# A change to a kernel

A Trainium2 kernel in raw Bass. Each change is traced through the code before it is run; then its result is given, and at the end why.

## The inputs

From the reference program:

~~~python
D_MODEL = 2048
BATCH = 1
SEQ = 1024
DEPTH = 1
CHUNK = 64
LEFT_CHUNKS = 8
N_BAND = LEFT_CHUNKS + 1
HEAD_DIM = 128
D_MIX = D_MODEL
D_A = D_MIX // 2
D_B = D_MIX - D_A
H_A = D_A // HEAD_DIM
H_B = D_B // HEAD_DIM
REL_CLIP = 128
H_IDX = 8
D_IDX = 64
TOPK_MAX = 256
Q_BLOCK = 128
D_PLE = 256
ROPE_THETA = 10000.0
LN_EPS = 1e-5
NEG = -1e30
ALPHA = (2.0 * DEPTH) ** 0.25
BETA = (8.0 * DEPTH) ** -0.25
SPLIT_SIZES = (D_A, D_A, D_A, D_A, D_B, HEAD_DIM, HEAD_DIM, D_B, H_IDX * D_IDX, D_IDX, H_IDX)
V_PARTS = (2, 6)
D_IN = sum(SPLIT_SIZES)
SPLIT_IDX = tuple(int(v) for v in np.cumsum(SPLIT_SIZES)[:-1])
kernel_name = 'hybrid_chunk_relpos_dsa_deepnorm'
_drawn_inputs = setup_inputs
def setup_inputs(seed: int = 0) -> dict:
    key = jax.random.key(seed)
    ks = jax.random.split(key, 14)
    f32 = jnp.float32
    x = jax.random.normal(ks[0], (BATCH, SEQ, D_MODEL), f32)
    p = jax.random.normal(ks[1], (DEPTH, BATCH, SEQ, D_PLE), f32)
    start = jax.random.randint(ks[2], (BATCH, 1), 0, 4096, dtype=jnp.int32)
    positions = start + jnp.arange(SEQ, dtype=jnp.int32)[None, :]
    col_scale = jnp.concatenate([jnp.full((n,), BETA if i in V_PARTS else 1.0, f32)
                                 for i, n in enumerate(SPLIT_SIZES)])
    w_in = jax.random.normal(ks[3], (DEPTH, D_MODEL, D_IN), f32) * (D_MODEL ** -0.5) * col_scale
    b_in = 0.01 * jax.random.normal(ks[4], (DEPTH, D_IN), f32)
    rel_bias = 0.2 * jax.random.normal(ks[5], (DEPTH, H_A, 2 * REL_CLIP + 1), f32)
    w_out = jax.random.normal(ks[6], (DEPTH, D_MIX, D_MODEL), f32) * (D_MIX ** -0.5) * BETA
    w_ple = jax.random.normal(ks[7], (DEPTH, D_PLE, D_MODEL), f32) * (D_PLE ** -0.5) * BETA
    w_ple_gate = jax.random.normal(ks[8], (DEPTH, D_MODEL, D_MODEL), f32) * (D_MODEL ** -0.5)
    b_ple_gate = 0.01 * jax.random.normal(ks[9], (DEPTH, D_MODEL), f32)
    ln_g = 1.0 + 0.02 * jax.random.normal(ks[10], (DEPTH, D_MODEL), f32)
    ln_b = 0.01 * jax.random.normal(ks[11], (DEPTH, D_MODEL), f32)
    return {'x': x, 'p': p, 'positions': positions, 'w_in': w_in, 'b_in': b_in, 'rel_bias': rel_bias,
            'w_out': w_out, 'w_ple': w_ple, 'w_ple_gate': w_ple_gate, 'b_ple_gate': b_ple_gate,
            'ln_g': ln_g, 'ln_b': ln_b}
def setup_inputs(seed=0):
    import zlib
    import numpy as np
    out = dict(_drawn_inputs(seed))
    spreads = {}
    factors = {'b_in': 8.0,
     'rel_bias': 8.0,
     'w_out': 3.039,
     'b_ple_gate': 54.87,
     'ln_g': 8.197,
     'ln_b': 16.649}
    for name, (base, spread) in spreads.items():
        noise = np.random.default_rng([zlib.crc32(name.encode()), seed]).standard_normal(out[name].shape)
        drawn = base * np.exp(spread * noise) if base else spread * noise
        out[name] = __import__('jax').numpy.asarray(drawn.astype(out[name].dtype))
    for name, factor in factors.items():
        out[name] = (out[name] * factor).astype(out[name].dtype)
    return out
~~~

## The kernel

This version passes the check below. Parts that the changes do not touch are left out, as marked.

~~~python
from contextlib import ExitStack
import numpy as np
import concourse.bass as bass
from concourse import mybir
F32 = mybir.dt.float32
F32R = mybir.dt.float32r
BF16 = mybir.dt.bfloat16
I32 = mybir.dt.int32
ALU = mybir.AluOpType
ACT = mybir.ActivationFunctionType
P = 128
SEQ = 1024
D_MODEL = 2048
# ... lines 14 to 17 left out
H_A = 8
# ... lines 19 to 29 left out
KT = D_MODEL // P
ST = SEQ // P
HALF = SEQ // 2
COL = 512
# ... lines 34 to 51 left out
class Store:
    def __init__(self, nc, ctx):
        self.nc, self.ctx = nc, ctx
    def sb(self, name, shape, dt=F32):
        return self.ctx.enter_context(self.nc.sbuf_tensor(name, shape, dt))
    def ps(self, name, shape):
        return self.ctx.enter_context(self.nc.psum_tensor(name, shape, F32))
class Chain:
    def __init__(self, eng, sem):
        self.eng, self.sem, self.n, self.base = eng, sem, 0, 0
# ... lines 62 to 71 left out
    def leave(self, count):
        assert self.n == self.per, self.n
# ... lines 74 to 80 left out
def rotary_argument(nc, step, ang, turns, arg, quarter, sign, before=None):
    step(nc.vector.tensor_scalar(turns, ang, 1.0 / (2 * np.pi), quarter, ALU.mult, ALU.add))
    step(nc.vector.tensor_scalar(turns, turns, ROUND, -ROUND, ALU.add, ALU.add))
    if before is not None:
        before()
    step(nc.vector.scalar_tensor_tensor(arg, turns, -TWO_PI_1, ang, ALU.mult, ALU.add))
    step(nc.vector.scalar_tensor_tensor(arg, turns, -TWO_PI_2, arg, ALU.mult, ALU.add))
    step(nc.vector.scalar_tensor_tensor(arg, turns, -TWO_PI_3, arg, ALU.mult, ALU.add))
    if quarter:
        step(nc.vector.tensor_scalar(arg, arg, 0.5 * np.pi, None, ALU.add))
# ... lines 91 to 93 left out
def load_index_phase(nc, block, sem, m, io):
    with ExitStack() as ctx:
        st = Store(nc, ctx)
        RAW, PART = 2, 4
        w_raw = st.sb("iw_raw", [P, RAW, 4, P])
        w_hi = st.sb("iw_hi", [P, PART, 4, P], F32R)
        w_lo = st.sb("iw_lo", [P, PART, 4, P], F32R)
        ki_hi = st.sb("ki_hi", [P, SEQ], F32R)
        ki_lo = st.sb("ki_lo", [P, SEQ], F32R)
        w_idx = st.sb("w_idx", [P, ST, H_IDX])
# ... lines 104 to 110 stand in the diff
        pos, ang, turns, rest = (m.scores[:, n * SEQ:(n + 1) * SEQ] for n in range(4))
        pos_i = rest.bitcast(I32)
        proj = [st.ps(f"i_proj{n}", [P, 2, COL]) for n in range(2)]
        dots = [st.ps(f"i_dots{n}", [P, 2, COL]) for n in range(2)]
        x_ps = [dots[g // 2][:, g % 2, :].rearrange("p (k q) -> p k q", k=4) for g in range(4)]
# ... lines 116 to 122 stand in the diff
        rel_in, rel_ok, rel_out = sem("rel_in"), sem("rel_ok"), sem("rel_out")
        raw_in = [sem("iw_in0"), sem("iw_in1")]
        hi_ok, lo_ok, chunk_used = sem("iw_hi_ok"), sem("iw_lo_ok"), sem("iw_used")
        plain_ok, rope_steps, roped, part_hi, part_lo = (
            sem("i_plain_ok"), sem("i_rope_steps"), sem("i_roped"), sem("i_part_hi"), sem("i_part_lo"))
        ki_both, wi_turned, wi_ok = sem("ki_both"), sem("wi_turned"), sem("wi_ok")
        dots_ok, relu_ok, score_ok, corner_ok = sem("dots_ok"), sem("relu_ok"), sem("score_ok"), sem("corner_ok")
        x_rows = io["x"].rearrange("(t p) d -> t p d", p=P)
        tables = [(m.sin_i, 0.0), (m.cos_i, 0.25)]
        TILES = 5
        cols = [(COL_KW, KW)] + [((COL_QI + t) * P, P) for t in range(4)]
        w_rows = io["w_in"].rearrange("(c k p) n -> c p k n", k=4, p=P)
# ... lines 135 to 140 stand in the diff
        m.index_scored = score_ok, len(steps)
        def parts(t, h):
            at, low, high = slice(h * COL, (h + 1) * COL), slice(0, D_IDX), slice(D_IDX, P)
            if t == 0:
                return [(low, ki_hi[low, at], ki_lo[low, at])]
            return [(low, qi[0][low, at], qi[0][high, at]), (high, qi[1][high, at], qi[1][low, at])]
# ... lines 147 to 155 stand in the diff
                    sp.wait_ge(lo_ok, k - RAW + 1)
                sp.dma_start(w_raw[:, k % RAW, :, 0:n], w_rows[k % 4, :, :, c0:c0 + n]).then_inc(raw_in[k % RAW], 16)
            for s in range(ST):
                x_tile(s)
                if s in (2, 4):
                    w_chunk(s - 2)
                    w_chunk(s - 1)
            for k in range(4, 4 * TILES):
                w_chunk(k)
                if k == 7:
                    sp.wait_ge(part_lo, 2)
                    sp.dma_start(f(ki_hi[D_IDX:P, :]), f(ki_hi[0:D_IDX, :])).then_inc(ki_both, 16)
                    sp.dma_start(f(ki_lo[D_IDX:P, :]), f(ki_lo[0:D_IDX, :])).then_inc(ki_both, 16)
            sp.wait_ge(rel_ok, 1)
            sp.dma_start(io["rel_pad"][:, 0:3 * P - 1], rel[:, 0:3 * P - 1]).then_inc(rel_out, 16)
            sp.wait_ge(rel_out, 16)
            pad = io["rel_pad"]
            sp.dma_start(io["rel_skew"], bass.AP(tensor=pad.tensor, offset=pad.offset + P - 1,
                                                 ap=[[3 * P, H_A], [-1, P], [1, 2 * P]])).then_inc(rel_out, 16)
            sp.wait_ge(rel_out, 32)
        @block.gpsimd
        def _(pool):
            nc.gpsimd.memset(m.ident, 0.0).then_inc(ident_zero, 1)
            pool.wait_ge(ident_zero, 1)
            nc.gpsimd.affine_select(out=m.ident, in_=m.ident, compare_op=ALU.not_equal, fill=1.0, base=0,
                                    pattern=[[-1, P]], channel_multiplier=1).then_inc(ident_ok, 1)
            for k in range(4 * TILES):
                n = cols[k // 4][1]
                pool.wait_ge(hi_ok, k + 1)
                nc.gpsimd.tensor_tensor(w_lo[:, k % PART, :, 0:n], w_raw[:, k % RAW, :, 0:n],
                                        f(w_hi[:, k % PART, :, 0:n]), ALU.subtract).then_inc(lo_ok, 1)
        @block.tensor
# ... lines 188 to 197 stand in the diff
                return matmul3(nc, proj[t % 2][0:n, h, :], w_hi[:, c % PART, k % 4, 0:n], w_lo[:, c % PART, k % 4, 0:n],
                               m.x_hi[:, k, at], m.x_lo[:, k, at], k == 0, k == KT - 1)
            with pe.Fori(0, ST // 4) as i:
                for j in range(2):
                    for g in range(4):
                        turn_group(i * 2 + j, j, 16 * (i + 1), g)
            for n in range(4 * (ST // 2)):
                s, g = ST // 2 + n // 4, n % 4
                turn_group(s, s % 2, 16 * (s // 2 + 1), g)
                if n == 0:
                    pe.wait_ge(x_free, 4 * (ST // 2 + 1))
                if n % 4 == 0:
                    pe.wait_ge(lo_ok, n // 4 + 1)
                product(0, n, 0)
            pe.wait_ge(small_in, 64)
            nc.tensor.transpose(b_ps, b_row[:], m.ident[0:BIAS_COLS, 0:BIAS_COLS]).then_inc(b_turned, 1)
            def dot(n):
                t, hh, b = steps[n]
                if n == 0:
                    pe.wait_ge(ki_both, 32)
# ... lines 218 to 224 stand in the diff
                    pe.wait_ge(part_lo, 2 * t + 4)
# ... lines 226 to 232 stand in the diff
            pe.wait_ge(x_free, 4 * (ST + 1))
            for t in range(TILES):
                if t >= 2:
                    pe.wait_ge(plain_ok, 2 * t - 2)
                if t == 1:
                    pe.wait_ge(b_ok, 1)
                for k in range(KT):
                    c = 4 * t + k // 4
                    for n in range(PER_TILE):
                        if t >= 2 and STEP_AT[n] == k:
                            dot((t - 2) * PER_TILE + n)
# ... lines 244 to 250 left out
                if t == 1:
                    pe.wait_ge(plain_ok, 2)
                    for h in range(2):
                        for j in range(4):
                            last = nc.tensor.transpose(w_ps[:, h, bass.ts(j, H_IDX)], plain[D_IDX:KW, h, bass.ts(j, P)],
                                                       m.ident[D_IDX:KW, D_IDX:KW])
                        last.then_inc(wi_turned, 1)
            for n in range(3 * PER_TILE, 4 * PER_TILE):
                dot(n)
        @block.scalar
        def _(act):
# ... lines 262 to 267 left out
            def x_parts(first, end):
                with act.Fori(first, end) as i:
                    for j in range(2):
                        s = i * 2 + j
                        for g in range(4):
                            act.wait_ge(x_turned, 4 * s + g + 1)
                            nc.scalar.copy(m.x_hi[:, 4 * g:4 * g + 4, bass.ds(s * P, P)], x_ps[g]).then_inc(x_hi_ok, 1)
            def split_hi(k):
                n = cols[k // 4][1]
                act.wait_ge(raw_in[k % RAW], 16 * (k // RAW + 1))
                if k >= PART:
                    act.wait_ge(chunk_used, k - PART + 1)
                nc.scalar.copy(w_hi[:, k % PART, :, 0:n], w_raw[:, k % RAW, :, 0:n]).then_inc(hi_ok, 1)
            def table(n):
                act.wait_ge(rest_ok, n + 1)
                nc.scalar.activation(tables[n][0], rest, ACT.Sin).then_inc(tab_ok, 1)
# ... lines 284 to 292 stand in the diff
            x_parts(ST // 4, ST // 4 + 1)
            split_hi(2)
            split_hi(3)
            x_parts(ST // 4 + 1, ST // 2)
            for t in range(TILES):
# ... lines 298 to 304 stand in the diff
                            if STEP_AT[j] // 4 == c:
                                relu((t - 2) * PER_TILE + j)
                bias = m.kw_bias if t == 0 else m.b_col[:, COL_QI + t - 1:COL_QI + t]
                act.wait_ge(chunk_used, 4 * (t + 1))
                if t < TILES - 1:
                    split_hi(4 * t + 7)
                if t == 0:
                    table(0)
                    table(1)
                if t == 0:
                    act.wait_ge(small_in, 64)
                if t == 1:
                    act.wait_ge(b_ok, 1)
                for h in range(2):
                    if t == 1:
                        act.wait_ge(part_lo, h + 1)
                        act.wait_ge(wi_turned, h + 1)
                    elif t:
                        act.wait_ge(part_lo, 2 * t - 1 + h)
                    nc.scalar.activation(plain[0:n, h, :], proj[t % 2][0:n, h, :], ACT.Identity, bias=bias[0:n, :])
                    for q in range(n // 32):
                        o = q ^ 1
# ... lines 327 to 332 stand in the diff
                        act.wait_ge(dots_ok, (t - 1) * PER_TILE)
                    for rows, hi, _ in parts(t, h):
                        last = nc.scalar.copy(hi, plain[rows, h, :])
                    last.then_inc(part_hi, 1)
            for n in range(3 * PER_TILE, 4 * PER_TILE):
                relu(n)
        @block.vector
        def _(dve):
            dve.sem_inc(x_free, 4)
            with dve.Fori(0, ST // 2) as i:
                for j in range(2):
                    s = i * 2 + j
                    for g in range(4):
                        dve.wait_ge(x_hi_ok, 4 * s + g + 1)
                        part = (slice(None), slice(4 * g, 4 * g + 4), bass.ds(s * P, P))
                        nc.vector.tensor_tensor(m.x_lo[part], x_ps[g], f(m.x_hi[part]), ALU.subtract).then_inc(x_free, 1)
# ... lines 349 to 351 left out
            dve.wait_ge(small_in, 64)
            tc.link(nc.vector.tensor_copy(pos, pos_i))
            tc.link(nc.vector.tensor_scalar(ang, pos, m.rotary[:, 0:1], None, ALU.mult))
            for n, (_, quarter) in enumerate(tables):
                rotary_argument(nc, tc.link, ang, turns, rest, quarter, m.rotary[:, 2:3], (lambda: dve.wait_ge(tab_ok, 1)) if n else None) \
                    .then_inc(rest_ok, 1)
            dve.wait_ge(rel_in, 16)
            nc.vector.tensor_copy(rel[:, 0:P - 1], rel[:, P - 1:P].to_broadcast([H_A, P - 1])).then_inc(rel_ok, 1)
            ch = Chain(dve, rope_steps)
            def score(n):
# ... lines 362 to 368 stand in the diff
                    nc.vector.tensor_scalar(at, d, wi, None, ALU.mult).then_inc(score_ok, 1)
                    return
                dve.wait_ge(score_ok, n if hh else n - PER_TILE + 2)
                nc.vector.scalar_tensor_tensor(at, d, wi, at, ALU.mult, ALU.add).then_inc(score_ok, 1)
            for t in range(TILES):
                r = D_IDX if t == 0 else P
                for h in range(2):
                    at = slice(h * COL, (h + 1) * COL)
                    dve.wait_ge(plain_ok, 2 * t + h + 1)
                    if t == 0 and h == 0:
                        dve.wait_ge(tab_ok, 2)
                    ch.step(nc.vector.tensor_tensor(plain[0:r, h, :], plain[0:r, h, :], m.cos_i[0:r, at], ALU.mult))
                    ch.link(nc.vector.tensor_tensor(swapped[0:r, h, :], swapped[0:r, h, :], m.sin_i[0:r, at], ALU.mult))
                    nc.vector.tensor_tensor(plain[0:r, h, :], plain[0:r, h, :], swapped[0:r, h, :], ALU.add).then_inc(roped, 1)
                    dve.wait_ge(part_hi, 2 * t + h + 1)
                    for rows, hi, lo in parts(t, h):
                        last = nc.vector.tensor_tensor(lo, plain[rows, h, :], f(hi), ALU.subtract)
# ... lines 386 to 391 left out
                if t:
                    for n in range((t - 1) * PER_TILE, t * PER_TILE):
                        score(n)
            for b in range(FIRST_PICKED, ST):
                end = SCORE_AT[b] + (b + 1) * P
                dve.wait_ge(score_ok, 4 * PER_TILE)
                nc.vector.memset(m.scores[0:CHUNK, end - CHUNK:end], NEG).then_inc(corner_ok, 1)
            dve.wait_ge(corner_ok, ST - FIRST_PICKED)
def gate_phase(nc, block, sem, m, io):
    with ExitStack() as ctx:
        st = Store(nc, ctx)
# ... lines 403 to 413 left out
        NP, NG = D_PLE // P, KT
        CH = NP + NG
        BLOCKS = D_MODEL // COL
# ... lines 417 to 431 left out
        def _(sp):
# ... lines 433 to 436 left out
            with sp.Fori(0, BLOCKS) as i:
                for c in range(CH):
                    sp.wait_ge(lo_ok, i * CH + c + 1)
                    rows = io["w_ple"][c * P:(c + 1) * P] if c < NP else io["w_pg"][(c - NP) * P:(c - NP + 1) * P]
                    sp.dma_start(w_raw[:, c % SLOTS, :], rows[:, bass.ds(i * COL, COL)]).then_inc(raw_in[c % SLOTS], 16)
                    if c == SLOTS:
                        sp.wait_ge(bank_free, (i + 1) * ST)
                        sp.dma_start(bias[:], io["b_pg"][bass.ds(i * COL, COL)].partition_broadcast(P)).then_inc(bias_in, 16)
        @block.gpsimd
        def _(pool):
            pool.sem_inc(lo_ok, SLOTS)
            with pool.Fori(0, BLOCKS) as i:
                for c in range(CH):
                    pool.wait_ge(hi_ok, i * CH + c + 1)
                    nc.gpsimd.tensor_tensor(w_lo[:, c % SLOTS, :], w_raw[:, c % SLOTS, :], f(w_hi[:, c % SLOTS, :]),
                                            ALU.subtract).then_inc(lo_ok, 1)
        @block.tensor
        def _(pe):
# ... lines 455 to 461 stand in the diff
                    last = nc.tensor.transpose(bank[s][:, bass.ts(k, P)], p_row[:, s, bass.ts(k, P)], m.ident)
                last.then_inc(p_turned, 1)
            pe.wait_ge(p_lo_ok, ST)
            with pe.Fori(0, BLOCKS) as i:
                for c in range(CH):
                    pe.wait_ge(lo_ok, i * CH + c + 1 + SLOTS)
                    for s in range(ST):
                        at = bass.ts(s, P)
                        if c == 0:
                            pe.wait_ge(bank_free, i * ST + s + 1)
# ... lines 472 to 488 left out
        def _(act):
            def split_hi(i, c):
                c, i = c % CH, i + c // CH
                act.wait_ge(raw_in[c % SLOTS], 16 * (i * (CH // SLOTS) + c // SLOTS + 1))
                old = c - SLOTS
                if old % CH == NP - 1:
                    act.wait_ge(ple_done, (i + old // CH + 1) * ST)
                elif old % CH == CH - 1:
                    if not (isinstance(i, int) and i == 0):
                        act.wait_ge(gate_done, i * ST)
                elif old >= 0 or not (isinstance(i, int) and i == 0):
                    before = (i + old // CH) * len(counted) + counted.index(old % CH) + 1
                    act.wait_ge(chunk_used, before)
                nc.scalar.copy(w_hi[:, c % SLOTS, :], w_raw[:, c % SLOTS, :]).then_inc(hi_ok, 1)
            def column_block(i, last):
                for c in range(CH):
                    if c + 2 < CH or not last:
                        split_hi(i, c + 2)
# ... lines 507 to 512 left out
                for s in range(ST + 1):
# ... lines 514 to 516 left out
                    if s and s % 2 == 0:
                        act.wait_ge(bank_free, i * ST + ST + s)
                        act.dma_start(out_cols[:, s - 2:s, bass.ds(i * COL, COL)], term[:, s - 2:s, :]).then_inc(term_out[s // 2 - 1], 16)
            act.wait_ge(*m.index_scored)
            for s in range(ST):
                act.wait_ge(p_turned, s + 1)
                nc.scalar.copy(pt_hi[:, :, bass.ts(s, P)], bank[s][:, 0:NP * P].rearrange("p (k q) -> p k q", k=NP)) \
                    .then_inc(p_hi_ok, 1)
            split_hi(0, 0)
            split_hi(0, 1)
# ... lines 527 to 531 left out
        def _(dve):
            dve.sem_inc(bank_free, ST)
            for s in range(ST):
                dve.wait_ge(p_hi_ok, s + 1)
                part = (slice(None), slice(None), bass.ts(s, P))
# ... lines 537 to 550 left out
            def column_block(i, pick):
                pick()
                dve.wait_ge(bias_in, 16 * (i + 1))
                for s in range(ST + 1):
                    if s < ST:
                        dve.wait_ge(gate_done, i * ST + s + 1)
                        nc.vector.tensor_tensor(bank[s][:], bank[s][:], bias[:], ALU.add).then_inc(biased, 1)
# ... lines 558 to 600 left out
def heads_phase(nc, block, sem, m, io):
    with ExitStack() as ctx:
        st = Store(nc, ctx)
# ... lines 604 to 622 left out
        proj = m.proj
# ... lines 624 to 627 left out
        v_tiles = lambda v, r: v[:, bass.ts(r, COL)].rearrange("p (t d) -> p t d", d=P)
# ... lines 629 to 647 left out
        A_TURN, B_TURN = 4 * PER, 2 * PER
# ... lines 649 to 658 left out
        def turn_b(j, last=False):
            tiles = [] if last else [("q", COL_QB + 1 + j, True), ("g", COL_GB + 1 + j, False)]
            c0 = (H_A + 1) * A_TURN
            return Turn(tiles, H_A + j, "B", j * B_TURN + c0, j * (B_TURN // SLOTS) + c0 // SLOTS,
# ... lines 663 to 699 left out
        def _(sp):
            sp.wait_ge(*m.masks_done)
            def run(t, more):
                for c in range(PER * len(t.tiles)):
# ... lines 704 to 709 left out
                    sp.dma_start(w_raw[:, c % SLOTS, :, :], w_rows[c % PER, :, :, bass.ds(tile * P, P)]) \
                        .then_inc(raw_in[c % SLOTS], 16)
                    if c == 4 and t.group == "A" and not ropes(t, "q"):
                        h = 0 if t.head is None else t.head + 1
                        wait(sp, band_ok, h)
                        sp.dma_start(toeplitz, io["rel_skew"][bass.ds(h, 1), :, :].rearrange("h p n -> p (h n)")) \
# ... lines 716 to 757 left out
        def _(pe):
            def scores(t, b):
# ... lines 760 to 767 left out
                for c0, c1 in zip(cuts, cuts[1:]):
                    at = slice(first * P + c0 - start, first * P + c1 - start)
                    last = matmul3(nc, s_ps[:, c0:c1], q_hi[:, bass.ts(b, P)], q_lo[:, bass.ts(b, P)], k_hi[:, at], k_lo[:, at],
                                   True, True)
                last.then_inc(s_ok, 1)
            def turn_round(t, rnd, src_tiles):
                wait(pe, turned_lo, rnd)
                for j, i in enumerate(src_tiles):
                    last = nc.tensor.transpose(t_ps[:, bass.ts(j, P)], prob[:, bass.ts(i, P)], m.ident)
                last.then_inc(turned, 1)
            def pv(t, b):
# ... lines 779 to 782 left out
                for i in range(n):
                    v_at = bass.ts(first + i, P)
# ... lines 785 to 787 left out
            def out_product(t, k):
                pe.wait_ge(o_lo_ok, k + 1)
                pe.wait_ge(y_lo_ok, k + 1)
                for s in range(HALF // P):
# ... lines 792 to 795 left out
                    last = matmul3(nc, proj[s // 2][:, bass.ts(s % 2, COL)], y_hi[:, k, bass.ts(s, P)], y_lo[:, k, bass.ts(s, P)],
                                   o_hi[:, k % 2, :], o_lo[:, k % 2, :], k == 0, k == KT - 1)
                last.then_inc(o_used, 1)
            def run(t, more):
                for pos in positions(t):
# ... lines 801 to 841 left out
                    for h in range(2):
                        at = slice(h * COL, (h + 1) * COL)
                        last = matmul3(nc, proj[tile % 2][:, at], w_hi[:, c % SLOTS, pos % KC, :], w_lo[:, c % SLOTS, pos % KC, :],
# ... lines 845 to 855 left out
        def _(act):
            def split_hi(t, c):
                act.wait_ge(raw_in[c % SLOTS], (t.raw0 + (c // SLOTS + 1)) * 16)
                wait(act, chunk_used, t.chunk0 + (c - SLOTS + 1))
                nc.scalar.copy(w_hi[:, c % SLOTS, :, :], w_raw[:, c % SLOTS, :, :]).then_inc(hi_ok, 1)
# ... lines 861 to 876 left out
            def run(t, more):
                for pos in positions(t):
# ... lines 879 to 882 left out
                    if pos == gate_at(t) and t.head is not None:
# ... lines 884 to 886 left out
                        nc.scalar.activation(gate[:], proj[1][:], ACT.Sigmoid, bias=m.b_col[:, bass.ds(col, 1)]).then_inc(gate_sig, 1)
# ... lines 888 to 891 left out
                    if t.head is not None and pos < ATTEND:
# ... lines 893 to 901 left out
                        if pos in EXP_AT:
# ... lines 903 to 906 left out
                            c0 = score_at(w)
                            nc.scalar.activation(prob[:, 0:w], s_ps[:, c0:c0 + w], ACT.Exp, bias=low[:, b:b + 1], scale=-1.0,
                                                 accum_out=total[:, b:b + 1]).then_inc(exp_ok, 1)
                    for role in "qk":
# ... lines 911 to 913 left out
                        bias = m.b_col[:, bass.ds(col, 1)]
                        done = role_at(t, role)
                        for h in range(2):
                            at = slice(h * COL, (h + 1) * COL)
                            number = 2 * (role == "k") + h
                            if ropes(t, role):
                                read, _, split = ROPE[role][h]
                                if pos == read:
                                    act.wait_ge(part_lo, t.parts0 + number)
                                    hold(act, chunk_used, t.chunk0 + done // KC)
                                    nc.scalar.activation(plain, proj[done // KT - 1][:, at], ACT.Identity, bias=bias)
                                    for lo, hi in ((0, 64), (64, 0)):
                                        last = nc.scalar.activation(swapped[lo:lo + 64, :], proj[done // KT - 1][hi:hi + 64, at],
# ... lines 927 to 932 left out
                            elif pos == PLAIN[role][h][0]:
# ... lines 934 to 936 left out
                                nc.scalar.activation(part(role, h)[0], proj[done // KT - 1][:, at], ACT.Identity, bias=bias) \
                                    .then_inc(part_hi, 1)
                    if has(t, "v"):
                        done = role_at(t, "v")
                        r0 = t.round0 + (0 if t.head is None else HEAD_ROUNDS)
                        if pos == done + 1:
                            wait(act, turned, r0)
                            hold(act, chunk_used, t.chunk0 + done // KC)
                            nc.scalar.activation(prob[:], proj[0][:], ACT.Identity, bias=m.b_col[:, bass.ds(t.tiles[2][1], 1)]) \
# ... lines 946 to 951 left out
                    if pos % KC == 1 and pos < KT * len(t.tiles):
                        c = pos // KC + LEAD
                        if c < PER * len(t.tiles) or more:
                            split_hi(t, c)
# ... lines 956 to 959 left out
                elif t.head is not None:
                    act.dma_start(io["y"][bass.ds(t.head, 1), :, :].rearrange("h p s -> p (h s)"), gate[:]).then_inc(y_out, 16)
# ... lines 962 to 967 left out
        def _(dve):
# ... lines 969 to 971 left out
            def run(t, more):
                for pos in positions(t):
# ... lines 974 to 979 left out
                    if pos == gate_at(t) + (1 if t.tiles else 0) and t.head is not None:
                        dve.wait_ge(gate_sig, t.head + 1)
                        col = COL_GA + t.head if t.group == "A" else t.head + (COL_GB - H_A)
                        nc.vector.scalar_tensor_tensor(gate[:], proj[1][:], m.b_col[:, bass.ds(col, 1)], gate[:], ALU.add, ALU.mult) \
                            .then_inc(gate_ok, 1)
                    if t.head is not None and pos < ATTEND:
                        if pos in PV_AT:
# ... lines 987 to 991 left out
                            nc.vector.tensor_tensor(pv_low[:], o_ps[:, 0:P], pv_low[:], ALU.add).then_inc(pv_steps, 1)
                            dve.wait_ge(pv_steps, blocks_before(t, b) * 2 + 2)
                            nc.vector.tensor_tensor(gate[:, bass.ts(b, P)], pv_low[:], gate[:, bass.ts(b, P)], ALU.mult) \
# ... lines 995 to 1002 left out
                        if pos in QK_AT:
# ... lines 1004 to 1013 left out
                            nc.vector.tensor_tensor_reduce(out=scored, in0=scored, in1=bias, scale=-SCALE, scalar=3e38,
                                                           op0=ALU.add, op1=ALU.min, accum_out=low[:, b:b + 1]).then_inc(low_ok, 1)
# ... lines 1016 to 1022 left out
                    for role in "qk":
# ... lines 1024 to 1027 left out
                        for h in range(2):
# ... lines 1029 to 1031 left out
                            if ropes(t, role):
                                _, rotate, split = ROPE[role][h]
                                if pos == rotate:
# ... lines 1035 to 1039 left out
                                    nc.vector.tensor_tensor(plain, plain, swapped, ALU.add).then_inc(roped, 1)
# ... lines 1041 to 1043 left out
                            elif pos == PLAIN[role][h][1]:
                                dve.wait_ge(part_hi, t.parts0 + (number + 1))
                                nc.vector.scalar_tensor_tensor(lo, proj[done // KT - 1][:, at], m.b_col[:, bass.ds(col, 1)], f(hi),
                                                               ALU.add, ALU.subtract).then_inc(part_lo, 1)
# ... lines 1048 to 1065 left out
PASSES = 2 * D_MODEL // COL
# ... lines 1067 to 1076 left out
def out_phase(nc, block, sem, m, io):
    with ExitStack() as ctx:
        st = Store(nc, ctx)
        RAW, SLOTS, STAGES = 4, 4, 3
        NS, NQ = HALF // P, D_MODEL // COL
        row = st.sb("row", [P, NS, D_MODEL])
        stage = st.sb("stage", [P, STAGES, COL])
        w_raw = st.sb("ow_raw", [P, RAW, COL])
        ln_g, ln_b = st.sb("ln_g", [P, D_MODEL]), st.sb("ln_b", [P, D_MODEL])
        w_hi = st.sb("ow_hi", [P, SLOTS, COL], F32R)
        w_lo = st.sb("ow_lo", [P, SLOTS, COL], F32R)
        stats = st.sb("stats", [P, NS, NQ, 6])
        mean_var = st.sb("mean_var", [P, NS, 2])
        dev = st.sb("dev", [P, NS, 4])
        odd_bank = [st.ps(f"o_bank{n}", [P, COL])[:] for n in range(NS)]
        even_bank = [m.proj[s // 2][:, bass.ts(s % 2, COL)] for s in range(NS)]
        y_hi, y_lo = m.x_hi, m.x_lo
        raw_in = [sem(f"ow_in{n}") for n in range(RAW)]
        stage_in = [sem(f"stage_in{n}") for n in range(STAGES)]
        hi_ok, lo_ok, chunk_used, out_done, bank_free = (
            sem("ow_hi_ok"), sem("ow_lo_ok"), sem("ow_used"), sem("out_done"), sem("o_bank_free"))
        y_hi_ok, stage_used = sem("y_hi_ok"), sem("stage_used")
# ... lines 1099 to 1105 stand in the diff
        plain = [c for c in order if not held(c)]
        counted = [c for c in plain if c[1] < KT - 1]
        FIRST_ROW_K = RAW - 1
        PAIR = 2 * KT
        PAIR_COUNTED = 2 * KT - HELD - 1
        x_item = lambda half, j: j if half == 0 else 2 * KT - 1 + j
        y_item = lambda k: KT + k
        w_rows = io["w_out"].rearrange("(k p) n -> k p n", p=P)
        rows_of = lambda t, half, s: t.rearrange("(h s p) n -> h s p n", h=2, p=P)[half, s]
        def parts(c):
# ... lines 1116 to 1119 left out
        def _(sp):
# ... lines 1121 to 1125 left out
            for n, (q, k) in enumerate(order):
                if n >= RAW:
                    sp.wait_ge(lo_ok, n - RAW + 1)
                sp.dma_start(w_raw[:, n % RAW, :], w_rows[k, :, bass.ts(q % NQ, COL)]).then_inc(raw_in[n % RAW], 16)
# ... lines 1130 to 1134 left out
                if q == 1 and FIRST_ROW_K <= k < FIRST_ROW_K + NS:
                    s = k - FIRST_ROW_K
                    sp.dma_start(row[:, s, :], rows_of(io["gate_term"], 0, s)).then_inc(term_in[s], 16)
                behind = k - FIRST_ROW_K
                for j in (range(max(0, 2 * behind), max(0, 2 * behind + 2)) if q == 1 and behind < FIRST_ROW_K else [k] if q in (1, NQ + 2) else []):
                    half = q // NQ
                    item(x_item(half, j), rows_of(io["x"], half, j // NQ)[:, bass.ts(j % NQ, COL)])
                if q == 2 and k < KT - 1:
                    item(y_item(k), io["y"][k, :, HALF:])
                if q == 3 and k == 0:
                    sp.dma_start(ln_g[:], io["ln_g"].partition_broadcast(P)).then_inc(ln_in, 16)
                    sp.dma_start(ln_b[:], io["ln_b"].partition_broadcast(P)).then_inc(ln_in, 16)
                for s in range(NS):
                    if q == NQ and k == 5 + 2 * s:
                        sp.wait_ge(ln_ok, s + 1)
                        sp.dma_start(rows_of(io["out"], 0, s), row[:, s, :]).then_inc(row_out[s], 16)
                    if q == NQ + 1 and k == 2 * s:
                        sp.wait_ge(row_out[s], 16)
# ... lines 1153 to 1159 stand in the diff
                sp.wait_ge(row_out[s], 48)
        @block.gpsimd
        def _(pool):
            def split_lo(n, c, raw):
                pool.wait_ge(hi_ok, n)
                hi, lo = parts(c)
                nc.gpsimd.tensor_tensor(lo, w_raw[:, raw, :], f(hi), ALU.subtract).then_inc(lo_ok, 1)
            pool.wait_ge(*m.y_staged_split)
            with pool.Fori(0, len(first_half) // SLOTS) as i:
                for c in range(SLOTS):
                    split_lo(i * SLOTS + (c + 1), first_half[c], c % RAW)
# ... lines 1171 to 1177 stand in the diff
                    nc.gpsimd.tensor_tensor(row[:, s, at], row[:, s, at], ln_b[:, at], ALU.add).then_inc(ln_ok, 1)
        @block.tensor
        def _(pe):
            def product(bank, c, s, release):
                half, k = c[0] // NQ, c[1]
                at = bass.ts(half * NS + s, P)
                hi, lo = parts(c)
                last = matmul3(nc, bank[s], y_hi[:, k, at], y_lo[:, k, at], hi, lo, k == 0, k == KT - 1)
                if k == KT - 1:
                    last.then_inc(out_done, 1)
                elif release:
                    last.then_inc(chunk_used, 1)
            def one_pass(q, chunks_before, free_before, in_order):
                bank = even_bank if q % 2 == 0 else odd_bank
                for k in range(KT):
# ... lines 1193 to 1196 left out
                    for s in range(NS):
                        if k == 0 and free_before is not None:
                            pe.wait_ge(bank_free, free_before + (s + 1))
                        if q == 1 and k == 0 and s == NS - 1:
                            pe.wait_ge(*m.last_y)
                        product(bank, c, s, s == NS - 1)
                if held((q, KT - 1)):
                    for s in range(NS):
# ... lines 1205 to 1210 left out
            one_pass(3, 0, NS, first_half)
            pe.wait_ge(stage_used, y_item(KT - 2) + 1)
            with pe.Fori(0, 2) as i:
                one_pass(NQ, i * PAIR + len(first_half), i * 2 * NS + 2 * NS, pass_pair(NQ))
                one_pass(NQ + 1, i * PAIR + len(first_half), i * 2 * NS + 3 * NS, pass_pair(NQ))
        @block.scalar
        def _(act):
            def split_hi(n, c):
                act.wait_ge(raw_in[n % RAW], 16 * (n // RAW + 1))
                q, k = c
                if held(c):
                    act.wait_ge(out_done, (q - 2) * NS)
                elif plain.index(c) >= SLOTS:
                    old = plain[plain.index(c) - SLOTS]
                    if old in counted:
                        act.wait_ge(chunk_used, counted.index(old) + 1)
                    else:
                        act.wait_ge(out_done, old[0] * NS)
                nc.scalar.copy(parts(c)[0], w_raw[:, n % RAW, :]).then_inc(hi_ok, 1)
            def root(half, s):
                act.wait_ge(root_in, half * NS + s + 1)
                nc.scalar.activation(dev[:, s, 1:2], dev[:, s, 0:1], ACT.Sqrt).then_inc(root_ok, 1)
            for n, (q, k) in enumerate(order):
# ... lines 1234 to 1237 left out
                split_hi(n, (q, k))
                if q == NQ and k in (2, 4, 6, 8):
                    root(0, (2, 4, 6, 8).index(k))
            for s in range(NS):
                root(1, s)
                act.wait_ge(scale_ok, s + 1)
                for h in range(2):
                    at = bass.ts(h, D_MODEL // 2)
                    nc.scalar.activation(row[:, s, at], row[:, s, at], ACT.Identity, bias=dev[:, s, 3:4], scale=dev[:, s, 2:3]) \
                        .then_inc(unit_ok, 1)
        @block.vector
        def _(dve):
            ch = Chain(dve, ln_steps)
            def add_x(half, j):
                n = x_item(half, j)
                at = row[:, j // NQ, bass.ts(j % NQ, COL)]
                dve.wait_ge(stage_in[n % STAGES], 16 * (n // STAGES + 1))
                nc.vector.scalar_tensor_tensor(at, stage[:, n % STAGES, :], ALPHA, at, ALU.mult, ALU.add).then_inc(stage_used, 1)
# ... lines 1256 to 1260 left out
            def add_y(q, s):
                at = row[:, s, bass.ts(q % NQ, COL)]
                if q:
                    dve.wait_ge(out_done, (q - 1) * NS + s + 1)
                dve.wait_ge(term_in[s], 16 * (q // NQ + 1))
                bank = even_bank if q % 2 == 0 else odd_bank
                nc.vector.tensor_tensor(at, bank[s], at, ALU.add).then_inc(bank_free, 1)
            def add_pass(q):
                for s in range(NS):
                    add_y(q, s)
                dve.wait_ge(bank_free, (q + 1) * NS)
            def row_stats(s, cols):
                for c in cols:
                    ch.step(nc.vector.bn_stats(stats[:, s, c, :], row[:, s, bass.ts(c, COL)]))
            def deviation(s):
                ch.wait()
                ch.link(nc.vector.bn_aggr(mean_var[:, s, :], stats[:, s, :, :]))
                nc.vector.tensor_scalar(dev[:, s, 0:1], mean_var[:, s, 1:2], LN_EPS, None, ALU.add).then_inc(root_in, 1)
            def one_over_root(half, s):
                dve.wait_ge(root_ok, half * NS + s + 1)
                ch.link(nc.vector.reciprocal(dev[:, s, 2:3], dev[:, s, 1:2]))
            def normalise(s):
                one_over_root(0, s)
                halves = [bass.ts(h, D_MODEL // 2) for h in range(2)]
                for at in halves:
                    ch.step(nc.vector.scalar_tensor_tensor(row[:, s, at], row[:, s, at], mean_var[:, s, 0:1], ln_g[:, at],
                                                           ALU.subtract, ALU.mult))
                ch.wait()
                nc.vector.scalar_tensor_tensor(row[:, s, :], row[:, s, :], dev[:, s, 2:3], ln_b[:], ALU.mult, ALU.add) \
                    .then_inc(ln_ok, 1)
            dve.wait_ge(*m.first_pass_done)
            for s in range(NS):
# ... lines 1293 to 1301 left out
            for s in range(NS):
# ... lines 1303 to 1305 left out
            for s in range(NS + 1):
                if s < NS:
# ... lines 1308 to 1315 left out
            dve.wait_ge(stage_used, x_item(1, KT - 1) + 1)
            add_pass(NQ + 2)
            for s in range(NS):
                row_stats(s, range(NQ - 1))
            def scale_row(s):
                for h in range(2):
                    at = bass.ts(h, D_MODEL // 2)
                    dve.wait_ge(unit_ok, 2 * s + h + 1)
                    nc.vector.tensor_tensor(row[:, s, at], row[:, s, at], ln_g[:, at], ALU.mult).then_inc(scaled, 1)
            for s in range(NS):
                add_y(PASSES - 1, s)
# ... lines 1327 to 1338 stand in the diff
        def sem(name):
            return ctx.enter_context(nc.semaphore(name))
        top = Store(nc, ctx)
        m.x_hi = top.sb("x_hi", [P, KT, SEQ], F32R)[:]
        m.x_lo = top.sb("x_lo", [P, KT, SEQ], F32R)[:]
        until_out = ExitStack()
        st = Store(nc, until_out)
        m.ident = st.sb("ident", [P, P])[:]
        m.b_col = st.sb("b_col", [P, BIAS_COLS])[:]
        m.kw_bias = st.sb("kw_bias", [KW, 1])[:]
        m.rotary = st.sb("rotary", [P, 4])[:]
# ... lines 1350 to 1352 left out
        with ExitStack() as until_picked:
            m.scores = Store(nc, until_picked).sb("scores", [P, SCORE_COLS])[:]
            load_index_phase(nc, block, sem, m, io)
            gate_phase(nc, block, sem, m, io)
        m.proj = [top.ps("proj0", [P, SEQ]), top.ps("proj1", [P, SEQ])]
# ... lines 1358 to 1367 left out
def kernel(x, p, positions, w_in, b_in, rel_bias, w_out, w_ple, w_ple_gate, b_ple_gate, ln_g, ln_b):
    import concourse.bacc as bacc
    from concourse.bass_utils import run_bass_kernel_spmd
    arrays = {
        "x": x.reshape(SEQ, D_MODEL), "p": p.reshape(SEQ, D_PLE), "positions": positions.reshape(SEQ),
        "w_in": w_in.reshape(D_MODEL, D_IN), "b_in": b_in.reshape(D_IN), "rel_bias": rel_bias.reshape(H_A, N_REL),
        "w_out": w_out.reshape(D_MODEL, D_MODEL), "w_ple": w_ple.reshape(D_PLE, D_MODEL),
        "w_pg": w_ple_gate.reshape(D_MODEL, D_MODEL), "b_pg": b_ple_gate.reshape(D_MODEL),
        "ln_g": ln_g.reshape(D_MODEL), "ln_b": ln_b.reshape(D_MODEL), "rotary": rotary_constants(),
# ... lines 1377 to 1379 left out
    for name, a in arrays.items():
        a = np.ascontiguousarray(a)
        feeds[f"in_{name}"] = a
        io[name] = nc.dram_tensor(f"in_{name}", a.shape, mybir.dt.from_np(a.dtype), kind="ExternalInput").ap()
    for name, shape in {"gate_term": (SEQ, D_MODEL), "rel_pad": (H_A, 3 * P), "rel_skew": (H_A, P, 2 * P),
                        "y": (H_A + H_B, HEAD_DIM, SEQ)}.items():
        io[name] = nc.dram_tensor(f"scratch_{name}", shape, F32, kind="Internal").ap()
    io["out"] = nc.dram_tensor("out_dram", (SEQ, D_MODEL), F32, kind="ExternalOutput").ap()
# ... lines 1388 to 1390 left out
~~~

## The check

Each version is built for the chip and then run in the instruction-level simulator with its race detector on. The run must end, and the outputs must be finite and agree with the reference within bounds. A version can fail by a data race, a semaphore race, a deadlock, NaN or inf, wrong values, a read of memory that it has not written, or a refusal by the build. The simulator fills memory that was never written with NaN and refuses most reads of bytes that still belong to an earlier tile.

## Change 1, to the kernel above

~~~diff
--- before.py
+++ after.py
@@ -104,7 +104,7 @@
         b_row = st.sb("b_row", [BIAS_COLS, P])
         rel = st.sb("rel", [H_A, 3 * P])
         with ExitStack() as rows:
-            x_row = Store(nc, rows).sb("x_row", [P, 2, D_MODEL])
+            x_row = Store(nc, rows).sb("x_row", [P, 4, D_MODEL // 2])
         qi = [st.sb("qi_even", [P, SEQ], F32R), st.sb("qi_odd", [P, SEQ], F32R)]
         plain = st.sb("i_plain", [P, 2, COL])
         swapped = st.sb("i_swapped", [P, 2, COL])
@@ -116,7 +116,7 @@
         b_ps = proj[1][:, 0, 0:BIAS_COLS]
         w_ps = dots[1]
         ident_zero, ident_ok = sem("ident_zero"), sem("ident_ok")
-        x_in = [sem("x_in0"), sem("x_in1")]
+        x_in = [sem(f"x_in{n}") for n in range(4)]
         small_in, b_turned, b_ok = sem("small_in"), sem("b_turned"), sem("b_ok")
         x_turned, x_hi_ok, x_free = sem("x_turned"), sem("x_hi_ok"), sem("x_free")
         tab_steps, rest_ok, tab_ok = sem("tab_steps"), sem("rest_ok"), sem("tab_ok")
@@ -135,6 +135,10 @@
         steps = [(t, hh, b) for t in range(4) for b in range(FIRST_PICKED, ST) for hh in range(2)]
         PER_TILE = len(steps) // 4
         STEP_AT = list(range(KT - 10, KT - 2)) + [KT - 3, KT - 2, KT - 1, KT - 1]
+        LAST_STEPS = 3 * PER_TILE
+        assert LAST_STEPS % 6 == 0
+        def dots_of(n):
+            return dots[n % 2] if n < LAST_STEPS else (dots + [proj[1]])[n % 3]
         m.index_weights_used = chunk_used, 4 * TILES
         m.index_proj_read = plain_ok, 2 * TILES
         m.index_dots_done = dots_ok, len(steps)
@@ -147,9 +151,10 @@
         @block.sync
         def _(sp):
             def x_tile(s):
-                if s >= 2:
-                    sp.wait_ge(x_free, 4 * s)
-                sp.dma_start(x_row[:, s % 2, :], x_rows[s]).then_inc(x_in[s % 2], 16)
+                for n in (2 * s, 2 * s + 1):
+                    if n >= 4:
+                        sp.wait_ge(x_free, 4 + 2 * (n - 4 + 1))
+                    sp.dma_start(x_row[:, n % 4, :], x_rows[s][:, bass.ts(n % 2, D_MODEL // 2)]).then_inc(x_in[n % 4], 16)
             def w_chunk(k):
                 c0, n = cols[k // 4]
                 if k >= RAW:
@@ -188,10 +193,11 @@
         def _(pe):
             pe.wait_ge(ident_ok, 1)
             def turn_group(s, j, x_count, g):
-                pe.wait_ge(x_in[j], x_count)
+                slot = 2 * j + g // 2
+                pe.wait_ge(x_in[slot], x_count)
                 pe.wait_ge(x_free, 4 * s + g + 1)
                 for k in range(4):
-                    last = nc.tensor.transpose(x_ps[g][:, k, :], x_row[:, j, bass.ts(4 * g + k, P)], m.ident)
+                    last = nc.tensor.transpose(x_ps[g][:, k, :], x_row[:, slot, bass.ts(4 * (g % 2) + k, P)], m.ident)
                 last.then_inc(x_turned, 1)
             def product(t, k, h):
                 c, n, at = 4 * t + k // 4, cols[t][1], slice(h * COL, (h + 1) * COL)
@@ -218,7 +224,7 @@
                 if n == 1:
                     pe.wait_ge(wi_ok, 1)
                 if n >= 2:
-                    pe.wait_ge(score_ok, n - 1)
+                    pe.wait_ge(score_ok, n - 1 if n < LAST_STEPS + 2 else n - 2)
                 if n % PER_TILE == 0:
                     pe.wait_ge(part_lo, 2 * t + 3)
                 if b == ST // 2 and hh == 0:
@@ -226,7 +232,7 @@
                 rows, at = slice(D_IDX * hh, D_IDX * hh + D_IDX), slice(b * P, b * P + P)
                 for c0 in range(0, (b + 1) * P, COL):
                     c1 = min(c0 + COL, (b + 1) * P)
-                    out = dots[n % 2][:, c0 // COL, 0:c1 - c0]
+                    out = dots_of(n)[:, c0 // COL, 0:c1 - c0]
                     nc.tensor.matmul(out, qi[hh][:, at], ki_hi[:, c0:c1], start=True, stop=False)
                     last = nc.tensor.matmul(out, qi[hh][rows, at], ki_lo[rows, c0:c1], start=False, stop=True)
                 last.then_inc(dots_ok, 1)
@@ -284,9 +290,10 @@
             def relu(n):
                 _, _, b = steps[n]
                 w = (b + 1) * P
-                d = dots[n % 2][:].rearrange("p a c -> p (a c)")[:, 0:w]
+                d = dots_of(n)[:].rearrange("p a c -> p (a c)")[:, 0:w]
                 act.wait_ge(dots_ok, n + 1)
                 nc.scalar.activation(d, d, ACT.Relu, scale=D_IDX ** -0.5).then_inc(relu_ok, 1)
+            EARLY = (8, 9)
             x_parts(0, ST // 4)
             split_hi(0)
             split_hi(1)
@@ -298,7 +305,7 @@
                 n = cols[t][1]
                 for c in range(4):
                     k = 4 * t + c + 3
-                    if c and k < 4 * TILES:
+                    if c and max(EARLY) < k < 4 * TILES or k < min(EARLY) and c:
                         split_hi(k)
                     if t >= 2:
                         for j in range(PER_TILE):
@@ -327,6 +334,9 @@
                         last = nc.scalar.activation(swapped[32 * q:32 * q + 32, h, :], proj[t % 2][32 * o:32 * o + 32, h, :],
                                                     ACT.Identity, bias=bias[32 * o:32 * o + 32, :])
                     last.then_inc(plain_ok, 1)
+                if t == 0:
+                    for k in EARLY:
+                        split_hi(k)
                 for h in range(2):
                     act.wait_ge(roped, 2 * t + h + 1)
                     if t >= 2 and h == 0:
@@ -362,7 +372,7 @@
                 t, hh, b = steps[n]
                 head, w = 2 * t + hh, (b + 1) * P
                 at = m.scores[:, SCORE_AT[b]:SCORE_AT[b] + w]
-                d = dots[n % 2][:].rearrange("p a c -> p (a c)")[:, 0:w]
+                d = dots_of(n)[:].rearrange("p a c -> p (a c)")[:, 0:w]
                 wi = w_idx[:, b, head:head + 1]
                 dve.wait_ge(relu_ok, n + 1)
                 if head == 0:
@@ -455,7 +465,7 @@
             for s in range(ST):
                 if s == 0:
                     pe.wait_ge(*m.index_proj_read)
-                if s == ST // 2:
+                if s == 2:
                     pe.wait_ge(*m.index_scored)
                 pe.wait_ge(p_in[s // 2], 16)
                 for k in range(NP):
@@ -1099,7 +1109,7 @@
         term_in = [sem(f"term_in{s}") for s in range(NS)]
         row_out = [sem(f"row_out{s}") for s in range(NS)]
         ln_in, ln_steps, root_in, root_ok, ln_ok = sem("ln_in"), sem("ln_steps"), sem("root_in"), sem("root_ok"), sem("ln_ok")
-        scale_ok, unit_ok, scaled = sem("scale_ok"), sem("unit_ok"), sem("scaled")
+        scale_ok, unit_ok, scaled, last_ok = sem("scale_ok"), sem("unit_ok"), sem("scaled"), sem("last_ok")
         held = lambda c: c[0] >= NQ and c[0] % 2 == 1 and c[1] >= KT - HELD
         first_half = [(q, k) for q in range(1, NQ) for k in range(KT)]
         order = first_half + pass_pair(NQ) + pass_pair(NQ + 2)
@@ -1153,7 +1163,10 @@
                         sp.dma_start(row[:, s, :], rows_of(io["gate_term"], 1, s)).then_inc(term_in[s], 16)
             for s in range(NS):
                 for h in range(2):
-                    sp.wait_ge(ln_ok, NS + 2 * s + h + 1)
+                    if s == NS - 1:
+                        sp.wait_ge(last_ok, h + 1)
+                    else:
+                        sp.wait_ge(ln_ok, NS + 2 * s + h + 1)
                     at = bass.ts(h, D_MODEL // 2)
                     sp.dma_start(rows_of(io["out"], 1, s)[:, at], row[:, s, at]).then_inc(row_out[s], 16)
             for s in range(NS):
@@ -1171,7 +1184,7 @@
             with pool.Fori(0, 2) as i:
                 for n, c in enumerate(pass_pair(NQ)):
                     split_lo(i * PAIR + (len(first_half) + n + 1), c, n % RAW)
-            for s in range(NS):
+            for s in range(NS - 1):
                 for h in range(2):
                     at = bass.ts(h, D_MODEL // 2)
                     pool.wait_ge(scaled, 2 * s + h + 1)
@@ -1327,12 +1340,16 @@
                 dve.wait_ge(bank_free, (PASSES - 1) * NS + s + 1)
                 row_stats(s, [NQ - 1])
                 deviation(s)
-                if s:
-                    scale_row(s - 1)
                 one_over_root(1, s)
                 nc.vector.scalar_tensor_tensor(dev[:, s, 3:4], mean_var[:, s, 0:1], -1.0, dev[:, s, 2:3], ALU.mult, ALU.mult) \
                     .then_inc(scale_ok, 1)
+                if s:
+                    scale_row(s - 1)
             scale_row(NS - 1)
+            for h in range(2):
+                at = bass.ts(h, D_MODEL // 2)
+                dve.wait_ge(scaled, 2 * (NS - 1) + h + 1)
+                nc.vector.tensor_tensor(row[:, NS - 1, at], row[:, NS - 1, at], ln_b[:, at], ALU.add).then_inc(last_ok, 1)
 def hybrid_layer_kernel(nc, io):
     m = Mem()
     with ExitStack() as ctx, nc.Block() as block:
~~~

### Trace

1. Hunks in order.
 - `x_row` becomes `[P, 4, D_MODEL // 2]`, and `x_in` becomes four semaphores.
 - `dots_of(n)` is added: `dots[n % 2]` below `LAST_STEPS`, then a rotation over `dots` plus `proj[1]`.
 - `x_tile` issues two half-row DMAs, with new `x_free` counts.
 - `turn_group` indexes `slot = 2 * j + g // 2`.
 - The `score_ok` count in `dot` changes, and `dot`, `relu` and `score` use `dots_of`.
 - On the scalar engine, `EARLY = (8, 9)` takes chunks 8 and 9 out of the t = 1 loop and splits them at t == 0, before the `part_hi` loop.
 - In the gate phase the `index_scored` wait moves from s == 4 to s == 2.
 - In the out phase `last_ok` is added, the last row's `ln_b` addition moves from the Pool engine to the Vector engine, and `scale_row(s - 1)` moves after `scale_ok`.

2. `x_row` size: 4 × 1024 × 4 B = 16 KiB per partition, the same as 2 × 2048 × 4 B. It still shares its place with the tensors allocated after `rows` closes. The first of those written is `plain`, after `act.wait_ge(chunk_used, 4 * (t + 1))`, and the PE products counted there follow every transpose of `x_row`. No new overlap arises.

3. Does a half-row load overwrite a slot that is still being read? Piece n reuses the slot of piece n-4 and waits for `x_free` ≥ 4 + 2(n-3). For n = 4 that is 6: the preset 4 plus groups 0 and 1 of tile 0, which are exactly piece 0. For n = 15 it is 28, that is 24 groups, so tile 5 is complete, and piece 11 is its second half. An `x_free` increment follows the subtraction from `x_ps`, which follows the transposes. The reuse is ordered.

4. Does the reader find the right slot and count? Tile s with j = s % 2 and group g needs piece 2s + g//2, in slot 2(s%2) + g//2, which is the code's `slot`. Columns `4 * (g % 2) + k` stay within the half. The count 16(s//2 + 1) matches n // 4 = s // 2. For tile 7, group 3: slot 3, count 64, four loads. Correct.

5. Scalar-engine order of splits. At t = 0, c = 1, 2, 3 gives k = 4, 5, 6, each below 8. After `chunk_used` ≥ 4 comes `split_hi(7)`. Then the tables and the `plain`/`swapped` copies run, and then `split_hi(8)` and `split_hi(9)`. At t = 1, k = 8 and 9 are skipped, 10 is split, then 11. At t = 2: 12, 13, 14, 15. The order of `hi_ok` is therefore still 0 to 19 with none lost or doubled.

6. What must be true for `split_hi(8)` to start? The first wait is `act.wait_ge(raw_in[k % RAW], 16 * (k // RAW + 1))`, that is `raw_in[0]` ≥ 80. Chunks 0, 2, 4 and 6 give 64, so the load of chunk 8 itself is needed. The second wait is `chunk_used` ≥ 5, which PE can reach at t = 1 from chunk 4.

7. When is chunk 8 loaded? The sync stream runs `for k in range(4, 4 * TILES): w_chunk(k)`, and at `k == 7` it executes `sp.wait_ge(part_lo, 2)` before the two `ki` copies. `w_chunk(8)` is the next trip. No hunk touches this. So the load of chunk 8 cannot be issued before `part_lo` reaches 2.

8. Who brings `part_lo` to 2? The Vector engine forms the low parts at t = 0, one count per half; its increment line is left out, but the waits `part_lo, h + 1` at t = 1 and `2 * t + 3` in `dot` agree with two per tile from zero. Each half first passes `dve.wait_ge(part_hi, 2 * t + h + 1)`, that is 1 and 2. `part_hi` comes from the scalar engine's loop `last.then_inc(part_hi, 1)`.

9. Where does that loop stand now? The inserted `if t == 0: for k in EARLY: split_hi(k)` precedes it in the same scalar stream. Thus the scalar engine waits on `raw_in[0]` ≥ 80, sync waits on `part_lo` ≥ 2, the Vector engine waits on `part_hi` ≥ 1, and that increment stands behind the scalar engine's wait. The cycle closes. Before the change `split_hi(8)` stood at t = 1, after both `part_hi` counts, so sync was released.

10. Can another increment break it? The only load in the index phase with `then_inc(raw_in[...])` is in `w_chunk`, called for 0 to 3, then 4 onward in order. The Trainium skill's overview has each engine run its own instruction stream and meet the others only through semaphores, so the scalar stream does not pass its own wait.

11. `dots_of`: `LAST_STEPS` is 36 with PER_TILE 12 (the length of `STEP_AT`), and 36 % 6 = 0. Step 36 uses `dots[0]`, last used at 34; 37 uses `dots[1]`, last used at 35; 38 takes `proj[1]`; 39 returns to `dots[0]` and waits for `score_ok` ≥ 37, covering step 36. `proj[1]` was last filled by t = 3, and t = 4 uses `proj[0]`. Slot reuse holds.

12. Gate wait at s == 2: the placement of `bank` is left out, so this is undecided. Out phase: the last row's addition waits on `scaled` ≥ 2·3 + h + 1 with both operands in SBUF; sync waits on `last_ok`; Pool still supplies `ln_ok` for rows 0 to 2. Moving `scale_row` after `scale_ok` removes no wait.

13. Weighing: the cycle in steps 6 to 9 does not depend on timing and is met in the first phase. The undecided gate-phase place lies beyond it. The run is expected to stop with the scalar, sync and Vector engines waiting on one another.

Verdict before the run: it deadlocks (chance of passing: 2 in 100).

### Result

The version deadlocked.

~~~text
DeadlockException: Deadlock detected!
simulate(): machine quiescent with 55 timeline(s) still parked — deadlock:
  core 0 I-1273: parked on SemWait { wait: SyncWait { sync_type: semaphore, id: 118, ant_name: Some("iw_in0"), wait_mode: sem_ge_imm, wait_value: Some(80), wait_reg: None }, receive_overhead_ns: 4 }
  core 0 I-150: parked on SemWait { wait: SyncWait { sync_type: semaphore, id: 120, ant_name: Some("iw_hi_ok"), wait_mode: sem_ge_imm, wait_value: Some(9), wait_reg: None }, receive_overhead_ns: 35 }
  core 0 I-1662: parked on SemWait { wait: SyncWait { sync_type: semaphore, id: 126, ant_name: Some("i_part_hi"), wait_mode: sem_ge_imm, wait_value: Some(1), wait_reg: None }, receive_overhead_ns: 7 }
[cut]
~~~

## Trying a fix

Step 9 found this cycle: iw_in0 at 80 is the scalar wait for chunk 8, and i_part_hi at 1 is the Vector wait behind it; iw_hi_ok at 9 is Pool's. Sync must load chunks 8 and 9 before its part_lo wait, keeping EARLY early.

~~~diff
--- before.py
+++ after.py
@@ -168,5 +168,5 @@
             for k in range(4, 4 * TILES):
                 w_chunk(k)
-                if k == 7:
+                if k == 9:
                     sp.wait_ge(part_lo, 2)
                     sp.dma_start(f(ki_hi[D_IDX:P, :]), f(ki_hi[0:D_IDX, :])).then_inc(ki_both, 16)
~~~

Loads 8 and 9 now need only lo_ok 7 and 8, supplied by splits up to 7. The scalar engine can then reach part_hi, and sync issues the ki copies before chunk 10, well before dot 0. The early splits still need chunk_used 5 and 6, hence b_ok; its producer is left out, likely ahead of the Vector tile loop. If it follows part_hi, another deadlock appears. That is the main risk. Chance of passing: 80 in 100.

The patched version passed the check.

The passing run confirms that the cycle is gone and that no later fault stops this version; it was not run on a chip. The patch cures the fault and adds no wait. `EARLY` stays whole, while the two `ki` copies are issued two loads later; dot 0 still waits for `ki_both` at 32. The forecast guessed where `b_ok` is raised; the pass rules out the feared deadlock, not every other place. The literal 9 must not fall below the last chunk in `EARLY`.

## Why change 1 failed

A wait may be moved earlier in its stream only if its producer does not depend on work that now stands behind it. The rule comes from the code, with the Trainium skill's overview: engines run their own streams and meet through semaphores. Before the change, both `part_hi` counts of t == 0 stood ahead of the split of chunk 8 in the scalar stream, and that order protected the sync wait. A chip would hang too, since no schedule meets the wait (not run).

The trace in hindsight. The forecast was right. Step 9 decided it, on steps 6 to 8. The Vector engine's `part_lo` increment at t = 0 is left out and was inferred in step 8; since that engine never passed its first `part_hi` wait, the exact count is immaterial. The place of `bank` in step 12 was left open; the patched version keeps the wait at s == 2 and passed, which settles it for the simulator only.

To carry over. When a wait-bearing step is moved earlier on one engine, follow its semaphore to the producing stream and check that nothing the producer waits on before that point comes, directly or through other streams, from work now behind the moved step.
